# A change to a kernel

A Trainium2 kernel in raw Bass for eight cores. Each change is traced through the code before it is run; then its result is given, and at the end why.

## The inputs

From the reference program:

~~~python
D_MODEL = 1024
BATCH = 8
SEQ = 2048
DEPTH = 1
DEC_BATCH = 128
DEC_SEQ = 1
PAST_LEN = 16384
D_MIX = 2 * D_MODEL
SSD_WIDTH = (3 * D_MIX) // 4
SSD_HEAD_DIM = 64
SSD_HEADS = SSD_WIDTH // SSD_HEAD_DIM
SSD_GROUPS = 4
SSD_HEADS_PER_GROUP = SSD_HEADS // SSD_GROUPS
SSD_STATE = 64
SSD_CONV_W = 4
SSD_CHUNK = 128
CONV_DIM = SSD_WIDTH + 2 * SSD_GROUPS * SSD_STATE
POOL_WIDTH = D_MIX - SSD_WIDTH
POOL_WINDOWS = (2, 4, 8, 16)
POOL_GROUPS = len(POOL_WINDOWS)
POOL_GROUP_DIM = POOL_WIDTH // POOL_GROUPS
POOL_MAX = max(POOL_WINDOWS)
D_FF = 128 * ((8 * D_MODEL // 3 + 127) // 128)
FFN_CONV_W = 3
IN_COLS = SSD_WIDTH + CONV_DIM + SSD_HEADS + POOL_WIDTH
EPS = 1e-6
def setup_inputs(seed: int = 0) -> dict:
    key = jax.random.key(seed)
    ks = jax.random.split(key, 24)
    f32 = jnp.float32
    L = DEPTH
    def nrm(k, shape, scale):
        return jax.random.normal(k, shape, f32) * scale
    dt0 = jnp.exp(jax.random.uniform(ks[10], (L, SSD_HEADS), f32, math.log(1e-3), math.log(1e-1)))
    return {
        "x_prompt": nrm(ks[0], (BATCH, SEQ, D_MODEL), 1.0),
        "x_sample": nrm(ks[1], (DEC_BATCH, DEC_SEQ, D_MODEL), 1.0),
        "state_ssm": nrm(ks[2], (L, DEC_BATCH, SSD_HEADS, SSD_HEAD_DIM, SSD_STATE), 0.1),
        "state_conv": nrm(ks[3], (L, DEC_BATCH, SSD_CONV_W - 1, CONV_DIM), 1.0),
        "state_pool": nrm(ks[4], (L, DEC_BATCH, POOL_MAX - 1, POOL_WIDTH), 1.0),
        "state_ffn_conv": nrm(ks[5], (L, DEC_BATCH, FFN_CONV_W - 1, 2 * D_FF), 1.0),
        "norm1_w": 1.0 + nrm(ks[6], (L, D_MODEL), 0.02),
        "w_in": nrm(ks[7], (L, D_MODEL, IN_COLS), D_MODEL ** -0.5),
        "conv_w": nrm(ks[8], (L, SSD_CONV_W, CONV_DIM), SSD_CONV_W ** -0.5),
        "conv_b": nrm(ks[9], (L, CONV_DIM), 0.02),
        "dt_bias": dt0 + jnp.log(-jnp.expm1(-dt0)),
        "a_log": jnp.log(jax.random.uniform(ks[11], (L, SSD_HEADS), f32, 1.0, 16.0)),
        "d_skip": 1.0 + nrm(ks[12], (L, SSD_HEADS), 0.1),
        "ssd_norm_w": 1.0 + nrm(ks[13], (L, SSD_WIDTH), 0.02),
        "pool_w": nrm(ks[14], (L, POOL_GROUPS, POOL_GROUP_DIM, POOL_GROUP_DIM), POOL_GROUP_DIM ** -0.5),
        "pool_scale": 1.0 + nrm(ks[15], (L, POOL_WIDTH), 0.1),
        "w_out": nrm(ks[16], (L, D_MIX, D_MODEL), D_MIX ** -0.5),
        "norm2_w": 1.0 + nrm(ks[17], (L, D_MODEL), 0.02),
        "w_up": nrm(ks[18], (L, D_MODEL, 2 * D_FF), D_MODEL ** -0.5),
        "ffn_conv_w": nrm(ks[19], (L, FFN_CONV_W, 2 * D_FF), FFN_CONV_W ** -0.5),
        "ffn_conv_b": nrm(ks[20], (L, 2 * D_FF), 0.02),
        "w_down": nrm(ks[21], (L, D_FF, D_MODEL), D_FF ** -0.5),
        "final_norm_w": 1.0 + nrm(ks[22], (D_MODEL,), 0.02),
    }
~~~

## The kernel

This version passes the check below. Parts that the changes do not touch are left out, as marked.

~~~python
import contextlib
import numpy as np
import concourse.bass as bass
import concourse.mybir as mybir
from concourse.bass_utils import run_bass_kernel_spmd
F32 = mybir.dt.float32
BF16 = mybir.dt.bfloat16
AF = mybir.ActivationFunctionType
ALU = mybir.AluOpType
AX = mybir.AxisListType
NCORES = 8
D = 1024
SEQ = 2048
NS = 16
# ... lines 15 to 21 left out
DFF = 2816
# ... lines 23 to 25 left out
T2 = 512
NT1 = SEQ // T1
NT2 = SEQ // T2
NEGBIG = -30000.0
class Signal:
# ... lines 31 to 35 left out
    def did(self, *event):
        self.count += self.step
        self.table[event] = self.count
        return self.sem, self.step
    def after(self, *event):
        return self.sem, self.table.get(event, 1)
    def total(self):
        return self.sem, max(self.table.values(), default=1)
def bc(ap, shape):
    return ap.to_broadcast(list(shape))
def build_pass(table):
# ... lines 47 to 49 left out
    EI, EO = "ExternalInput", "ExternalOutput"
# ... lines 51 to 55 left out
    st_ffn = dram("st_ffn", [NS, 2, 2 * DFF], EI)
# ... lines 57 to 73 left out
    y_p = dram("y_p", [SEQ, D], EO)
    y_s = dram("y_s", [NS, D], EO)
# ... lines 76 to 81 left out
    ffn_p = dram("ffn_p", [2, 2 * DFF], EO)
    ffn_s = dram("ffn_s", [NS, 2, 2 * DFF], EO)
    x2s = dram("x2s", [SEQ + NS, D], "Internal")
# ... lines 85 to 89 left out
    st = contextlib.ExitStack()
    def signal(name, step=1):
        return Signal(nc, st, name, table, step)
    def sb(stack, name, shape, dt=F32):
        return stack.enter_context(nc.sbuf_tensor(name, list(shape), dt))
    ps = st.enter_context(nc.psum_tensor("ps", [128, 8, 512], F32))
    ident = sb(st, "ident", [128, 128])
    identb = sb(st, "identb", [128, 128], BF16)
    tri = sb(st, "tri", [128, 128])
    ones = sb(st, "ones", [128, 128])
    negtri = sb(st, "negtri", [128, 128], BF16)
    tri16 = sb(st, "tri16", [128, 128], BF16)
    vecA = sb(st, "vecA", [128, 112])
    vecB = sb(st, "vecB", [128, 176])
    a_bc = sb(st, "a_bc", [128, H])
    dtb_bc = sb(st, "dtb_bc", [128, H])
# ... lines 106 to 112 stand in the diff
    ssdw = vecA[:, 96:108]
    pscale = vecA[:, 108:112]
    def cw(k, c):
        return vecA[:, 16 + k * 16 + c:17 + k * 16 + c]
    def cb(c):
        return vecA[:, 80 + c:81 + c]
    def fw(k, c):
        return vecB[:, k * 44 + c:k * 44 + c + 1]
    def fb(c):
        return vecB[:, 132 + c:133 + c]
# ... lines 123 to 172 left out
    init_pool = signal("init_pool")
    init_dve = signal("init_dve")
    xin_ld = [signal(f"xin_ld{j}", 16) for j in range(2)]
    xres_ld = [signal(f"xres_ld{j}", 16) for j in range(2)]
    x2_st = [signal(f"x2_st{j}", 16) for j in range(2)]
    chan_bt = signal("chan_bt")
    win_edge = signal("win_edge")
# ... lines 180 to 187 stand in the diff
    f_hn_dve = signal("f_hn_dve")
    up_mm = signal("up_mm")
    up_act = signal("up_act")
    up_dve = signal("up_dve")
    up_pool = signal("up_pool")
    dn_mm = signal("dn_mm")
    dn_act = signal("dn_act")
    dn_dve = signal("dn_dve")
    stf_ld = signal("stf_ld", 16)
    stf_tr = signal("stf_tr")
    stf_dve = signal("stf_dve")
    smp_up_mm = signal("smp_up_mm")
    smp_up_act = signal("smp_up_act")
    smp_up_dve = signal("smp_up_dve")
    row_tr = signal("row_tr")
    row_act = signal("row_act")
    row_st = signal("row_st", 16)
# ... lines 205 to 207 left out
    tail_st = signal("tail_st", 16)
    ws = st.enter_context(contextlib.ExitStack())
    WA = sb(ws, "WA", [128, 8 * INC + 16 * D], BF16)
    w_in_sb = WA[:, 0:8 * INC].rearrange("p (k c) -> p k c", k=8)
    w_out_sb = WA[:, 8 * INC:8 * INC + 16 * D].rearrange("p (k c) -> p k c", k=16)
    pw16 = sb(ws, "pw16", [128, 4, 128], BF16)
    junk = sb(ws, "junk", [128, D], BF16)
# ... lines 215 to 220 stand in the diff
    zs = sb(sst, "zs", [NS, SSDW])
    Rs = sb(sst, "Rs", [128, 16, NS])
    stc_tok = sb(sst, "stc_tok", [48, CONVD])
    stcT = sb(sst, "stcT", [128, 16, NS, 3])
    accs = sb(sst, "accs", [128, 16, NS])
    tmps = sb(sst, "tmps", [128, 16, NS])
    xa_s = sb(sst, "xa_s", [128, 16, NS])
    xbc_tok = sb(sst, "xbc_tok", [NS, CONVD])
    raw_tok = sb(sst, "raw_tok", [NS, CONVD])
    vTs = sb(sst, "vTs", [128, 4, NS])
    v_tok = sb(sst, "v_tok", [NS, POOLW])
    stp_tok = [sb(sst, f"stp_tok{i}", [120, POOLW]) for i in range(2)]
# ... lines 233 to 258 left out
    with nc.Block() as block:
        @block.sync
        def _(e):
            for i, (dst, pieces) in enumerate(vec_pieces):
                if i:
                    e.wait_ge(*vec_tr.after(i - 1))
                r0 = 0
                for src, n in pieces:
                    e.dma_start(out=stage_v[r0:r0 + n, :], in_=src).then_inc(*vec_in[i].did(r0))
# ... lines 268 to 270 left out
            e.dma_start(out=D_bc[:], in_=d_skip.partition_broadcast(128)).then_inc(*bc_in.did("D"))
            e.dma_start(out=fnw_bc[:], in_=final_norm_w.partition_broadcast(128)).then_inc(*bc_in.did("fnw"))
# ... lines 273 to 275 left out
            e.dma_start(out=conv_s[:, 2, :], in_=raw_tok[:]).then_inc(*smp_out.did("conv"))
# ... lines 277 to 290 left out
            e.wait_ge(*spread_st.total())
# ... lines 292 to 310 left out
            e.dma_start(out=x2s[SEQ:SEQ + NS, :], in_=xs_in[:]).then_inc(*smp_out.did("x2"))
            e.wait_ge(*smp_out.total())
            for i in range(3):
                e.wait_ge(*hb_st[i].total())
        @block.gpsimd
        def _(e):
            e.memset(ident[:], 1.0).then_inc(*const_made.did("ident1"))
            e.wait_ge(*const_made.after("ident1"))
            e.affine_select(ident[:], ident[:], [[-1, 128]], ALU.is_equal, 0.0,
                            base=0, channel_multiplier=1).then_inc(*const_made.did("ident"))
# ... lines 321 to 354 left out
        def _(e):
            def rstd(col, n, rows, ev):
# ... lines 357 to 389 left out
            for g in range(4):
                e.wait_ge(*smp_pe.after("pool", g))
                e.activation(ycatTs[:, 12 + g, :], ps[:, 7, 64 + g * NS:64 + (g + 1) * NS], AF.Copy,
                             scale=pscale[:, g:g + 1]).then_inc(*smp_act.did("pool", g))
# ... lines 394 to 401 left out
            for g in range(4):
                if g:
                    e.wait_ge(*smp_act.after("ysq", g - 1))
                e.activation(junk[0:NS, 0:384], y_tok[:, g * 384:(g + 1) * 384], AF.Square,
                             accum_out=ssq4[0:NS, g:g + 1]).then_inc(*smp_act.did("ysq", g))
# ... lines 407 to 409 left out
            for g in range(4):
                e.activation(y_tok[:, g * 384:(g + 1) * 384], y_tok[:, g * 384:(g + 1) * 384], AF.Copy,
                             scale=ssq4[0:NS, g:g + 1]).then_inc(*smp_act.did("yn", g))
# ... lines 413 to 441 left out
            e.tensor_tensor(accs[:], Rs[:], bcw(3), ALU.mult).then_inc(*smp_dve.did("acc", 3))
# ... lines 443 to 447 left out
                e.tensor_tensor(tmps[:], stcT[:, :, :, k], bcw(k), ALU.mult).then_inc(*smp_dve.did("tap", k))
# ... lines 449 to 472 left out
            e.tensor_tensor(Tb[:, 0, :], B_r[:], C_r[:], ALU.mult).then_inc(*smp_dve.did("bc"))
# ... lines 474 to 626 left out
    CBANK = (3, 4, 7)
    SUMS = []
# ... lines 629 to 644 left out
    with nc.Block() as block:
# ... lines 646 to 985 left out
        def _(e):
# ... lines 987 to 993 left out
            for ti in range(NT1):
# ... lines 995 to 1000 left out
                for c in range(16):
                    R = Rst[c % 2]
# ... lines 1003 to 1005 left out
                    e.tensor_copy(R[:, 0:3], halo[:, c, :]).then_inc(*conv_pool.did(ti, c, "load"))
                    e.wait_ge(*conv_act.after(ti, c, "raw"))
                    e.wait_ge(*conv_pool.after(ti, c, "load"))
                    e.tensor_copy(halo[:, c, :], R[:, T1:T1 + 3]).then_inc(*conv_pool.did(ti, c, "save"))
# ... lines 1010 to 1027 left out
        def _(e):
            norm_tile(e, 0)
            for ti in range(NT1):
                for j in range(2):
# ... lines 1032 to 1034 left out
                    e.activation(dt_tok[:, j, :], dt_tok[:, j, :], AF.Ln, bias=1.0,
                                 scale=1.0).then_inc(*dt_act.did(ti, j, "dt"))
# ... lines 1037 to 1046 left out
                for c in range(16):
                    R = Rst[c % 2]
                    accp = ps[:, CBANK[c % 3], 0:T1]
# ... lines 1050 to 1060 left out
                for g in range(4):
                    e.wait_ge(*pool_mm.after(ti, g | 1))
                    e.activation(ycatT[:, 12 + g, :], ps[:, 5 + g // 2, (g % 2) * T1:(g % 2 + 1) * T1], AF.Copy,
                                 scale=pscale[:, g:g + 1]).then_inc(*win_act.did(ti, g))
# ... lines 1065 to 1075 left out
            for q in range(6):
                e.wait_ge(*tail_pe.after("state", q))
                e.activation(ybuf[:, q * 128:(q + 1) * 128], ps[:, q % 2, 0:128], AF.Copy).then_inc(*tail_act.did("state", q))
        @block.vector
        def _(e):
            for h in range(H):
                e.tensor_scalar(Dmat[:, h, :], ident[:], D_bc[:, h:h + 1], None, ALU.mult).then_inc(*init_dve.did(h))
            hn_evict(e, 0, (0, 1))
            for ti in range(NT1):
                for j in range(2):
                    e.wait_ge(*proj_mm.after(ti, "dt", 1))
                    e.tensor_tensor(dt_tok[:, j, :], ps[:, 2, j * 128:j * 128 + H], dtb_bc[:],
                                    ALU.add).then_inc(*dt_dve.did(ti, j))
                for c in range(16):
                    R = Rst[c % 2]
                    accp = ps[:, CBANK[c % 3], 0:T1]
                    e.wait_ge(*conv_act.after(ti, c, "tap"))
                    e.wait_ge(*conv_pool.after(ti, c, "load"))
                    for k in range(3):
                        if k:
                            e.wait_ge(*conv_dve.after(ti, c, k - 1))
                        e.scalar_tensor_tensor(accp, R[:, k:k + T1], cw(k, c), accp,
                                               ALU.mult, ALU.add).then_inc(*conv_dve.did(ti, c, k))
                    if c >= 2:
                        chan_evict(e, ti, c - 2)
                for g in range(4):
                    e.wait_ge(*win_pool.after(ti, "sum", LASTSUM[g]))
# ... lines 1103 to 1106 left out
                    if ti == 0:
# ... lines 1108 to 1111 left out
                        e.tensor_tensor(junkB[:, 0:n], WIN[g][:, 15:15 + n], invc[:, 0:n],
                                        ALU.mult).then_inc(*win_edge.did(g, "mean"))
# ... lines 1114 to 1122 left out
        def _(e):
            hn_transpose(e, 0, (0, 1))
            for ti in range(NT1):
# ... lines 1126 to 1144 left out
                for c in range(16):
                    col = SSDW + c * 128
                    if c >= 3:
                        e.wait_ge(*(chan_act.after(ti, c - 3, "silu")))
# ... lines 1149 to 1164 left out
            for q in range(4):
                if q < 2:
                    e.wait_ge(*ssd_dve.after(NT1 - 1, 1, "state", q))
                else:
                    e.wait_ge(*tail_act.after("conv", q - 2))
                e.wait_ge(*conv_pool.total())
                for i in range(4):
                    t = e.transpose(ps[0:3, 6 + q % 2, i * 128:(i + 1) * 128], halo[:, q * 4 + i, :], ident[:])
                t.then_inc(*tail_pe.did("conv", q))
            e.wait_ge(*tail_act.after("conv", 2))
            for i in range(4):
                t = e.transpose(ps[0:15, 6, i * 128:(i + 1) * 128], V[:, i, T1:T1 + 15], ident[:])
            t.then_inc(*tail_pe.did("pool"))
            for q in range(6):
                e.wait_ge(*(res_dve.after(NT1 - 1, 1, q) if q < 2 else tail_act.after("state", q - 2)))
                e.transpose(ps[:, q % 2, 0:128], H32[:, q * 128:(q + 1) * 128], ident[:]).then_inc(*tail_pe.did("state", q))
    pst.close()
    ws.close()
    fst = contextlib.ExitStack()
    w_up_sb = sb(fst, "w_up_sb", [128, 8, 2 * DFF], BF16)
    w_dn_sb = sb(fst, "w_dn_sb", [128, 22, D], BF16)
# ... lines 1186 to 1348 stand in the diff
            for b, (lo, hi) in enumerate(UPB):
                e.dma_start(out=w_up_sb[:, :, lo * 128:hi * 128],
                            in_=w_up_v[:, :, lo * 128:hi * 128]).then_inc(*w_up_in[b].did())
            for fc in range(22):
                e.dma_start(out=w_dn_sb[:, fc, :], in_=w_down[fc * 128:(fc + 1) * 128, :]).then_inc(*w_dn_in.did(fc))
            e.wait_ge(*halo2_made.after())
            for t in range(NT2):
# ... lines 1356 to 1504 stand in the diff
def build_nc():
    table = {}
    build_pass(table)
    return build_pass(table)
_NC_CACHE = {}
def kernel(x_prompt, x_sample, state_ssm, state_conv, state_pool, state_ffn_conv,
# ... lines 1511 to 1550 left out
    R = res.results
# ... lines 1552 to 1565 left out
~~~

## The check

Each version is built for the chip and then run in the instruction-level simulator with its race detector on. The run must end, and the outputs must be finite and agree with the reference within bounds. A version can fail by a data race, a semaphore race, a deadlock, NaN or inf, wrong values, a read of memory that it has not written, or a refusal by the build. The simulator fills memory that was never written with NaN and refuses most reads of bytes that still belong to an earlier tile.

## Change 1, to the kernel above

~~~diff
--- before.py
+++ after.py
@@ -106,7 +106,6 @@
     D_bc = sb(st, "D_bc", [128, H])
     fnw_bc = sb(st, "fnw_bc", [128, D])
     invc = sb(st, "invc", [128, 16])
-    stage_v = sb(st, "stage_v", [128, 128])
     eps_t = sb(st, "eps_t", [128, 1])
     n1w = vecA[:, 0:8]
     n2w = vecA[:, 8:16]
@@ -180,8 +179,8 @@
     halo2_made = signal("halo2_made")
     w_up_in = [signal(f"w_up_in{i}", 16) for i in range(12)]
     w_dn_in = signal("w_dn_in", 16)
-    xb_ld = [signal(f"xb_ld{j}", 16) for j in range(4)]
-    ag_ld = [signal(f"ag_ld{j}", 16) for j in range(2)]
+    xb_ld = [signal(f"xb_ld{j}", 16) for j in range(2)]
+    xr_ld = [signal(f"xr_ld{j}", 16) for j in range(2)]
     y_st = [signal(f"y_st{j}", 16) for j in range(2)]
     f_norm_act = signal("f_norm_act")
     f_hn_tr = signal("f_hn_tr")
@@ -215,6 +214,7 @@
     ssq = sb(ws, "ssq", [128, 8])
     ssq4 = sb(ws, "ssq4", [128, 4])
     sst = contextlib.ExitStack()
+    stage_v = sb(sst, "stage_v", [128, 128])
     xs_in = sb(sst, "xs_in", [NS, D])
     hnTs = sb(sst, "hnTs", [128, 8, NS], BF16)
     dt_s = sb(sst, "dt_s", [NS, H])
@@ -1186,163 +1186,186 @@
     w_up_v = w_up.rearrange("(k p) c -> p k c", p=128)
     halo2 = sb(fst, "halo2", [128, 44, 2])
     ssq2 = sb(fst, "ssq2", [128, 8])
-    xin2 = [sb(fst, f"xin2_{i}", [128, D]) for i in range(2)]
+    hn2T = sb(fst, "hn2T", [128, 8, T2], BF16)
+    hnS = sb(fst, "hnS", [128, 8, NS], BF16)
+    R = sb(fst, "R", [128, 4, 2 + T2])
+    A = sb(fst, "A", [128, 4, T2])
+    actT = sb(fst, "actT", [128, 22, T2], BF16)
+    actS = sb(fst, "actS", [128, 22, NS], BF16)
+    xb = sb(fst, "xb", [128, 2, D])
+    xr = sb(fst, "xr", [128, 2, D])
+    uraw = sb(fst, "uraw", [128, 44 * NS])
     junk2 = sb(fst, "junk2", [128, D], BF16)
-    hn2T = sb(fst, "hn2T", [128, 8, T2], BF16)
-    RR = sb(fst, "RR", [128, 4, 2 + T2])
-    xb = [xin2[0][:], xin2[1][:], RR[:, 0:2, :].rearrange("p a b -> p (a b)")[:, 0:D],
-          RR[:, 2:4, :].rearrange("p a b -> p (a b)")[:, 0:D]]
-    ag = [sb(fst, f"ag{i}", [128, T2]) for i in range(2)]
-    actT = sb(fst, "actT", [128, 22, T2], BF16)
-    stf_tok = sb(fst, "stf_tok", [32, 4 * 128])
-    stfT = sb(fst, "stfT", [128, 44, NS, 2])
-    uraw = sb(fst, "uraw", [128, 44, NS])
-    rst2 = sb(fst, "rst2", [16, 512])
+    stf_in = xr[:].rearrange("p a b -> p (a b)")[:, 0:11 * 128].rearrange("p (q c) -> p q c", q=11)
+    stfT = xb[:].rearrange("p a b -> p (a b)")[:, 0:44 * NS * 2]
+    stfV = stfT.rearrange("p (c b k) -> p c b k", c=44, b=NS)
+    Aflat = A[:].rearrange("p a b -> p (a b)")
+    SW = 22 * NS
+    accS = [Aflat[:, 0:SW], Aflat[:, SW:2 * SW]]
+    tmpS = Aflat[:, 2 * SW:3 * SW]
+    rows_s = Aflat[:, 3 * SW:3 * SW + 768].rearrange("p (i c) -> p i c", i=6)
+    rows_p = Aflat[:, 3 * SW + 768:3 * SW + 896]
     UPB = []
     for g4 in range(6):
         lo, hi = 4 * g4, min(22, 4 * g4 + 4)
         UPB += [(lo, hi), (22 + lo, 22 + hi)]
     up_block = {cc: b for b, (lo, hi) in enumerate(UPB) for cc in range(lo, hi)}
-    stf_flat = st_ffn.rearrange("b k c -> (b k) c")
-    SMP = NT2
-    def subtiles(t):
-        return [(0, NS)] if t == SMP else [(j, 128) for j in range(4)]
+    LAST = NT2 - 1
+    SJ = 4
+    def norm_blocks(t):
+        return [(j, 128) for j in range(4)] + ([(SJ, NS)] if t == LAST else [])
     def Rt(half, fc):
-        return RR[:, 2 * half + fc % 2, :]
-    def before3(t, fc):
-        return (t, fc - 3) if fc >= 3 else (t - 1, (21, 19, 20)[fc])
-    def half_cols(v, half):
-        return v[:, half * 22:(half + 1) * 22]
+        return R[:, 2 * half + fc % 2, :]
+    def At(half, fc):
+        return A[:, 2 * half + fc % 2, :]
+    def dn_bank(j):
+        return 6 if j % 2 == 0 else 4
+    def c3(v):
+        return v.rearrange("p (c b) -> p c b", c=22)
     with nc.Block() as block:
-        def load_tile(e, t):
-            if t == SMP:
-                for pc in range(11):
-                    if pc:
-                        e.wait_ge(*stf_tr.after(pc - 1))
-                    e.dma_start(out=stf_tok[:], in_=stf_flat[:, pc * 512:(pc + 1) * 512]).then_inc(*stf_ld.did(pc))
-            for j, nr in subtiles(t):
-                if t:
-                    if j < 2:
-                        e.wait_ge(*f_hn_tr.after(t - 1, j, 1))
-                    else:
-                        for fc in (20, 21):
-                            e.wait_ge(*up_dve.after(t - 1, fc, j - 2, 1))
-                            e.wait_ge(*up_pool.after(t - 1, fc, j - 2, "save"))
-                r0 = t * T2 + j * 128
-                e.dma_start(out=xb[j][0:nr, :], in_=x2s[r0:r0 + nr, :]).then_inc(*xb_ld[j].did(t))
-        def store_tile(e, t):
-            for j, nr in subtiles(t):
-                r0 = t * T2 + j * 128
-                for hh in range(2):
-                    if j:
-                        e.wait_ge(*y_st[hh].after(t, j - 1))
-                    elif t < SMP:
-                        e.wait_ge(*up_dve.after(t, 20 + hh, "act"))
-                    else:
-                        e.wait_ge(*(smp_up_dve.after("act") if hh == 0 else y_st[1].after(t - 1, 3)))
-                    e.dma_start(out=ag[hh][0:nr, :], in_=x2s[r0:r0 + nr, hh * 512:(hh + 1) * 512]).then_inc(*ag_ld[hh].did(t, j))
-                for hh in range(2):
-                    e.wait_ge(*dn_dve.after(t, j, hh, "y"))
-                    dst = (y_s if t == SMP else y_p[r0:r0 + nr, :])[:, hh * 512:(hh + 1) * 512]
-                    e.dma_start(out=dst, in_=ag[hh][0:nr, :]).then_inc(*y_st[hh].did(t, j))
-        def norm_rows(e, t):
-            for j, nr in subtiles(t):
-                sq = ssq2[0:nr, j:j + 1]
-                if j:
-                    e.wait_ge(*f_norm_act.after(t, j - 1, "xn"))
-                e.wait_ge(*xb_ld[j].after(t))
-                e.activation(junk2[0:nr, :], xb[j][0:nr, :], AF.Square, accum_out=sq).then_inc(*f_norm_act.did(t, j, "sq"))
-                e.wait_ge(*f_norm_act.after(t, j, "sq"))
-                e.activation(sq, sq, AF.Ln, scale=1.0 / D, bias=eps_t[0:nr, :]).then_inc(*f_norm_act.did(t, j, "ln"))
-                e.wait_ge(*f_norm_act.after(t, j, "ln"))
-                e.activation(sq, sq, AF.Exp, scale=-0.5).then_inc(*f_norm_act.did(t, j, "rstd"))
-                e.wait_ge(*f_norm_act.after(t, j, "rstd"))
-                e.activation(xb[j][0:nr, :], xb[j][0:nr, :], AF.Copy, scale=sq).then_inc(*f_norm_act.did(t, j, "xn"))
+        def load_rows(e, t, j):
+            n = 128 if j < SJ else NS
+            if j >= 2:
+                e.wait_ge(*f_hn_tr.after(t, j - 2, 1))
+            elif t:
+                e.wait_ge(*f_hn_tr.after(t - 1, j + 2, 1))
+            r0 = t * T2 + j * 128
+            e.dma_start(out=xb[0:n, j % 2, :], in_=x2s[r0:r0 + n, :]).then_inc(*xb_ld[j % 2].did(t, j))
+        def load_residual(e, t, j):
+            n = 128 if j < SJ else NS
+            if j >= 2:
+                e.wait_ge(*y_st[j % 2].after(t, j - 2))
+            elif t == LAST:
+                e.wait_ge(*stf_tr.after(10))
+            elif t:
+                e.wait_ge(*y_st[j].after(t - 1, j + 2))
+            r0 = t * T2 + j * 128
+            e.dma_start(out=xr[0:n, j % 2, :], in_=x2s[r0:r0 + n, :]).then_inc(*xr_ld[j % 2].did(t, j))
+        def store_rows(e, t, j):
+            n = 128 if j < SJ else NS
+            r0 = t * T2 + j * 128
+            e.wait_ge(*dn_dve.after(t, j, "y"))
+            e.dma_start(out=y_p[r0:r0 + n, :] if j < SJ else y_s, in_=xr[0:n, j % 2, :]).then_inc(*y_st[j % 2].did(t, j))
+        def norm_rows(e, t, j, n):
+            x, sq = xb[0:n, j % 2, :], ssq2[0:n, j:j + 1]
+            e.wait_ge(*xb_ld[j % 2].after(t, j))
+            e.activation(junk2[0:n, :], x, AF.Square, accum_out=sq).then_inc(*f_norm_act.did(t, j, "sq"))
+            e.wait_ge(*f_norm_act.after(t, j, "sq"))
+            e.activation(sq, sq, AF.Ln, scale=1.0 / D, bias=eps_t[0:n, :]).then_inc(*f_norm_act.did(t, j, "ln"))
+            e.wait_ge(*f_norm_act.after(t, j, "ln"))
+            e.activation(sq, sq, AF.Exp, scale=-0.5).then_inc(*f_norm_act.did(t, j, "rstd"))
+            e.wait_ge(*f_norm_act.after(t, j, "rstd"))
+            e.activation(x, x, AF.Copy, scale=sq).then_inc(*f_norm_act.did(t, j, "xn"))
+        def final_rstd(e, t, j):
+            n = 128 if j < SJ else NS
+            sq = ssq2[0:n, 5 + j % 2:6 + j % 2]
+            e.wait_ge(*dn_dve.after(t, j, "add", 1))
+            e.activation(junk2[0:n, :], xr[0:n, j % 2, :], AF.Square, accum_out=sq).then_inc(*dn_act.did(t, j, "sq"))
+            e.wait_ge(*dn_act.after(t, j, "sq"))
+            e.activation(sq, sq, AF.Ln, scale=1.0 / D, bias=eps_t[0:n, :]).then_inc(*dn_act.did(t, j, "ln"))
+            e.wait_ge(*dn_act.after(t, j, "ln"))
+            e.activation(sq, sq, AF.Exp, scale=-0.5).then_inc(*dn_act.did(t, j, "rstd"))
         def gate_silu(e, t, fc):
             e.wait_ge(*up_dve.after(t, fc, 0, 1))
-            if fc >= 2:
-                e.wait_ge(*up_dve.after(t, fc - 2, "act"))
-            elif t:
-                e.wait_ge(*y_st[fc].after(t - 1, 3))
-            e.activation(ag[fc % 2][:], ps[:, fc % 3, :], AF.Silu).then_inc(*up_act.did(t, fc, "silu"))
-        def final_sq(e, t):
-            for j, nr in subtiles(t):
-                for hh in range(2):
-                    e.wait_ge(*dn_dve.after(t, j, hh, "add"))
-                    if hh:
-                        e.wait_ge(*dn_act.after(t, j, 0))
-                    e.activation(junk2[0:nr, 0:512], ag[hh][0:nr, :], AF.Square,
-                                 accum_out=ssq2[0:nr, 4 + hh:5 + hh]).then_inc(*dn_act.did(t, j, hh))
-                sq = ssq2[0:nr, 6:7]
-                e.wait_ge(*dn_dve.after(t, j, "sum"))
-                e.activation(sq, sq, AF.Ln, scale=1.0 / D, bias=eps_t[0:nr, :]).then_inc(*dn_act.did(t, j, "ln"))
-                e.wait_ge(*dn_act.after(t, j, "ln"))
-                e.activation(sq, sq, AF.Exp, scale=-0.5).then_inc(*dn_act.did(t, j, "rstd"))
+            e.activation(At(0, fc), At(0, fc), AF.Silu).then_inc(*up_act.did(t, fc, "silu"))
         def gate_mult(e, t, fc):
             e.wait_ge(*up_act.after(t, fc, "silu"))
             e.wait_ge(*up_dve.after(t, fc, 1, 1))
-            e.tensor_tensor(actT[:, fc, :], ag[fc % 2][:], ps[:, 3 + fc % 3, :], ALU.mult).then_inc(*up_dve.did(t, fc, "act"))
-        def final_rows(e, t):
-            for j, nr in subtiles(t):
-                for hh in range(2):
-                    e.wait_ge(*ag_ld[hh].after(t, j))
-                    e.wait_ge(*dn_mm.after(t, j, hh))
-                    e.tensor_tensor(ag[hh][0:nr, :], ps[0:nr, 6 + hh, :], ag[hh][0:nr, :],
-                                    ALU.add).then_inc(*dn_dve.did(t, j, hh, "add"))
-                e.wait_ge(*dn_act.after(t, j, 1))
-                e.tensor_tensor(ssq2[0:nr, 6:7], ssq2[0:nr, 4:5], ssq2[0:nr, 5:6], ALU.add).then_inc(*dn_dve.did(t, j, "sum"))
-                e.wait_ge(*dn_act.after(t, j, "rstd"))
-                for hh in range(2):
-                    e.scalar_tensor_tensor(ag[hh][0:nr, :], ag[hh][0:nr, :], ssq2[0:nr, 6:7],
-                                           fnw_bc[0:nr, hh * 512:(hh + 1) * 512], ALU.mult,
-                                           ALU.mult).then_inc(*dn_dve.did(t, j, hh, "y"))
-        def hn_evict2(e, t):
-            for j, nr in subtiles(t):
-                for half in range(2):
-                    e.wait_ge(*f_hn_tr.after(t, j, half))
-                    e.tensor_tensor(hn2T[:, half * 4:half * 4 + 4, j * 128:j * 128 + nr],
-                                    ps[:, 6 + half, 0:4 * nr].rearrange("p (k t) -> p k t", k=4),
-                                    bc(n2w[:, half * 4:half * 4 + 4].unsqueeze(2), [128, 4, nr]),
-                                    ALU.mult).then_inc(*f_hn_dve.did(t, j, half))
-        def hn_transpose2(e, t):
-            for j, nr in subtiles(t):
-                e.wait_ge(*f_norm_act.after(t, j, "xn"))
-                for half in range(2):
-                    if j:
-                        e.wait_ge(*f_hn_dve.after(t, j - 1, half))
-                    elif t:
-                        e.wait_ge(*dn_dve.after(t - 1, 3, half, "add"))
-                    for q in range(4):
-                        kc = half * 4 + q
-                        tr = e.transpose(ps[:, 6 + half, q * nr:(q + 1) * nr], xb[j][0:nr, kc * 128:(kc + 1) * 128],
-                                         ident[0:nr, 0:nr])
-                    tr.then_inc(*f_hn_tr.did(t, j, half))
-        def down(e, t):
-            for j, nr in subtiles(t):
-                for hh in range(2):
-                    if j:
-                        e.wait_ge(*dn_dve.after(t, j - 1, hh, "add"))
-                    else:
-                        e.wait_ge(*f_hn_dve.after(t, 0 if t == SMP else 3, hh))
-                    for fc in range(22):
-                        m = e.matmul(ps[0:nr, 6 + hh, :], actT[:, fc, j * 128:j * 128 + nr], w_dn_sb[:, fc, hh * 512:(hh + 1) * 512],
-                                     start=fc == 0, stop=fc == 21)
-                    m.then_inc(*dn_mm.did(t, j, hh))
+            e.tensor_tensor(actT[:, fc, :], At(0, fc), At(1, fc), ALU.mult).then_inc(*up_dve.did(t, fc, "act"))
+        def tap(e, t, fc, half, k):
+            cc = 22 * half + fc
+            if k == 0:
+                e.wait_ge(*up_act.after(t, fc, half, "tap"))
+                e.wait_ge(*up_pool.after(t, fc, half, "load"))
+            else:
+                e.wait_ge(*up_dve.after(t, fc, half, 0))
+            e.scalar_tensor_tensor(At(half, fc), Rt(half, fc)[:, k:k + T2], fw(k, cc), At(half, fc),
+                                   ALU.mult, ALU.add).then_inc(*up_dve.did(t, fc, half, k))
+        def hn_evict2(e, t, j, n):
+            dst = hn2T[:, :, j * 128:j * 128 + n] if j < SJ else hnS[:]
+            for half in range(2):
+                e.wait_ge(*f_hn_tr.after(t, j, half))
+                e.tensor_tensor(dst[:, half * 4:half * 4 + 4, :],
+                                ps[:, 2 * (j % 2) + half, 0:4 * n].rearrange("p (k t) -> p k t", k=4),
+                                bc(n2w[:, half * 4:half * 4 + 4].unsqueeze(2), [128, 4, n]),
+                                ALU.mult).then_inc(*f_hn_dve.did(t, j, half))
+        def residual_rows(e, t, j):
+            n = 128 if j < SJ else NS
+            e.wait_ge(*xr_ld[j % 2].after(t, j))
+            for hh in range(2):
+                e.wait_ge(*dn_mm.after(t, j, hh))
+                e.tensor_tensor(xr[0:n, j % 2, hh * 512:(hh + 1) * 512], ps[0:n, dn_bank(j) + hh, :],
+                                xr[0:n, j % 2, hh * 512:(hh + 1) * 512], ALU.add).then_inc(*dn_dve.did(t, j, "add", hh))
+        def final_rows(e, t, j):
+            n = 128 if j < SJ else NS
+            e.wait_ge(*dn_act.after(t, j, "rstd"))
+            e.scalar_tensor_tensor(xr[0:n, j % 2, :], xr[0:n, j % 2, :], ssq2[0:n, 5 + j % 2:6 + j % 2], fnw_bc[0:n, :],
+                                   ALU.mult, ALU.mult).then_inc(*dn_dve.did(t, j, "y"))
+        def hn_transpose2(e, t, j, n):
+            e.wait_ge(*f_norm_act.after(t, j, "xn"))
+            for half in range(2):
+                b = 2 * (j % 2) + half
+                if j >= 2:
+                    e.wait_ge(*f_hn_dve.after(t, j - 2, half))
+                elif t:
+                    e.wait_ge(*up_act.after(t - 1, 20 + half, j, "tap"))
+                for q in range(4):
+                    kc = half * 4 + q
+                    tr = e.transpose(ps[:, b, q * n:(q + 1) * n], xb[0:n, j % 2, kc * 128:(kc + 1) * 128], ident[0:n, 0:n])
+                tr.then_inc(*f_hn_tr.did(t, j, half))
+        def down(e, t, j):
+            n = 128 if j < SJ else NS
+            for hh in range(2):
+                b = dn_bank(j) + hh
+                if j >= 2:
+                    e.wait_ge(*dn_dve.after(t, j - 2, "add", hh))
+                elif t == LAST and j == 1:
+                    e.wait_ge(*smp_up_dve.after(hh, "tap", 2))
+                elif t and t < LAST:
+                    e.wait_ge(*dn_dve.after(t - 1, j + 2, "add", hh))
+                if j == SJ:
+                    e.wait_ge(*smp_up_dve.after("act"))
+                for fc in range(22):
+                    if j == 0 and hh == 0 and fc >= 20:
+                        e.wait_ge(*up_dve.after(t, fc, "act"))
+                    m = e.matmul(ps[0:n, b, :], actT[:, fc, j * 128:j * 128 + n] if j < SJ else actS[:, fc, :],
+                                 w_dn_sb[:, fc, hh * 512:(hh + 1) * 512], start=fc == 0, stop=fc == 21)
+                m.then_inc(*dn_mm.did(t, j, hh))
         @block.sync
         def _(e):
-            load_tile(e, 0)
+            for j in range(4):
+                load_rows(e, 0, j)
             for t in range(NT2):
-                load_tile(e, t + 1)
-                store_tile(e, t)
-            store_tile(e, SMP)
-            for r in range(22):
-                e.wait_ge(*row_act.after(r))
-                dst, n = (ffn_s[:, 1, :], NS) if r < 11 else (ffn_p, 2)
-                e.dma_start(out=dst[:, r % 11 * 512:(r % 11 + 1) * 512], in_=rst2[0:n, :]).then_inc(*row_st.did(r))
+                if t < LAST:
+                    load_rows(e, t + 1, 0)
+                    load_rows(e, t + 1, 1)
+                else:
+                    for j in range(2):
+                        e.wait_ge(*y_st[j].after(t - 1, j + 2))
+                    for c in range(4):
+                        e.dma_start(out=stf_in[c * 32:(c + 1) * 32],
+                                    in_=st_ffn.rearrange("b k (q c p) -> c (b k) q p", c=4, p=128)[c]).then_inc(*stf_ld.did(c))
+                load_residual(e, t, 0)
+                load_residual(e, t, 1)
+                for j in range(4):
+                    if t < LAST and j + 2 < len(norm_blocks(t + 1)):
+                        load_rows(e, t + 1, j + 2)
+                    store_rows(e, t, j)
+                    if j < 2 or (t == LAST and j == 2):
+                        load_residual(e, t, j + 2)
+                if t == LAST:
+                    e.wait_ge(*row_act.after("s", 1))
+                    for i in range(6):
+                        n = min(8, 44 - 8 * i)
+                        e.dma_start(out=ffn_s[:, 1, i * 1024:i * 1024 + n * 128].rearrange("b (c p) -> c b p", c=n),
+                                    in_=rows_s[0:n * NS, i, :]).then_inc(*row_st.did(i))
+                    e.wait_ge(*row_act.after("p"))
+                    e.dma_start(out=ffn_p.rearrange("k (c p) -> c k p", c=44), in_=rows_p[0:88, :]).then_inc(*row_st.did("p"))
+                    store_rows(e, t, SJ)
             e.wait_ge(*row_st.total())
             e.wait_ge(*ffn_old_st.total())
-            for hh in range(2):
-                e.wait_ge(*y_st[hh].total())
+            for j in range(2):
+                e.wait_ge(*y_st[j].total())
         @block.gpsimd
         def _(e):
             e.memset(halo2[:], 0.0).then_inc(*halo2_made.did())
@@ -1356,149 +1379,164 @@
                 for fc in range(22):
                     for half in range(2):
                         cc = 22 * half + fc
-                        R = Rt(half, fc)
-                        if fc < 2:
-                            e.wait_ge(*f_hn_tr.after(t, 3, 1))
-                        else:
+                        if fc >= 2:
                             e.wait_ge(*up_dve.after(t, fc - 2, half, 1))
                             e.wait_ge(*up_pool.after(t, fc - 2, half, "save"))
+                        elif t:
+                            e.wait_ge(*up_dve.after(t - 1, 20 + fc, half, 1))
                         if t:
                             e.wait_ge(*up_pool.after(t - 1, fc, half, "save"))
-                        e.tensor_copy(R[:, 0:2], halo2[:, cc, :]).then_inc(*up_pool.did(t, fc, half, "load"))
+                        e.tensor_copy(Rt(half, fc)[:, 0:2], halo2[:, cc, :]).then_inc(*up_pool.did(t, fc, half, "load"))
                         e.wait_ge(*up_act.after(t, fc, half, "raw"))
                         e.wait_ge(*up_pool.after(t, fc, half, "load"))
-                        e.tensor_copy(halo2[:, cc, :], R[:, T2:T2 + 2]).then_inc(*up_pool.did(t, fc, half, "save"))
+                        e.tensor_copy(halo2[:, cc, :], Rt(half, fc)[:, T2:T2 + 2]).then_inc(*up_pool.did(t, fc, half, "save"))
         @block.scalar
         def _(e):
-            norm_rows(e, 0)
+            for j in range(4):
+                norm_rows(e, 0, j, 128)
             for t in range(NT2):
                 for fc in range(22):
                     for half in range(2):
                         cc = 22 * half + fc
-                        accp = ps[:, 3 * half + fc % 3, :]
+                        accp = ps[:, 2 * half + fc % 2, :]
                         e.wait_ge(*up_mm.after(t, fc, half))
-                        if fc >= 2:
-                            e.wait_ge(*up_dve.after(t, fc - 2, half, 1))
-                            e.wait_ge(*up_pool.after(t, fc - 2, half, "save"))
+                        if fc >= 2 or t:
+                            before = (t, fc - 2) if fc >= 2 else (t - 1, 20 + fc)
+                            e.wait_ge(*up_pool.after(*before, half, "save"))
+                            e.wait_ge(*up_dve.after(*before, "act"))
                         e.activation(Rt(half, fc)[:, 2:2 + T2], accp, AF.Copy).then_inc(*up_act.did(t, fc, half, "raw"))
-                        e.activation(accp, accp, AF.Identity, scale=fw(2, cc),
+                        e.activation(At(half, fc), accp, AF.Identity, scale=fw(2, cc),
                                      bias=fb(cc)).then_inc(*up_act.did(t, fc, half, "tap"))
                     if fc:
                         gate_silu(e, t, fc - 1)
                 gate_silu(e, t, 21)
-                norm_rows(e, t + 1)
-                final_sq(e, t)
+                if t < LAST:
+                    norm_rows(e, t + 1, 0, 128)
+                    for j in range(4):
+                        if j < 3:
+                            norm_rows(e, t + 1, j + 1, 128)
+                        elif t + 1 == LAST:
+                            norm_rows(e, t + 1, SJ, NS)
+                        final_rstd(e, t, j)
             for half in range(2):
                 e.wait_ge(*smp_up_mm.after(half))
-                e.activation(half_cols(uraw, half), ps[:, 3 * half, 0:22 * NS].rearrange("p (c b) -> p c b", c=22),
-                             AF.Copy).then_inc(*smp_up_act.did(half))
+                e.activation(uraw[:, half * SW:(half + 1) * SW], ps[:, 4 + half, 0:SW], AF.Copy).then_inc(*smp_up_act.did(half))
             e.wait_ge(*smp_up_dve.after(0, "conv"))
-            e.wait_ge(*y_st[0].after(NT2 - 1, 3))
-            e.activation(ag[0][:, 0:22 * NS], RR[:, 0, 0:22 * NS], AF.Silu).then_inc(*smp_up_act.did("silu"))
-            final_sq(e, SMP)
+            e.activation(accS[0], accS[0], AF.Silu).then_inc(*smp_up_act.did("silu"))
+            final_rstd(e, LAST, 0)
+            for b in range(2):
+                e.wait_ge(*row_tr.after("s", b))
+                w = 512 if b == 0 else 256
+                e.activation(rows_s[:, 4 * b:4 * b + w // 128, :].rearrange("p i c -> p (i c)"), ps[:, b, 0:w],
+                             AF.Copy).then_inc(*row_act.did("s", b))
+            e.wait_ge(*row_tr.after("p"))
+            e.activation(rows_p[0:88, :], ps[0:88, 2, 0:128], AF.Copy).then_inc(*row_act.did("p"))
             e.dma_start(out=ffn_s[:, 0, :], in_=st_ffn[:, 1, :]).then_inc(*ffn_old_st.did())
-            for r in range(22):
-                n = NS if r < 11 else 2
-                e.wait_ge(*row_tr.after(r))
-                if r:
-                    e.wait_ge(*row_st.after(r - 1))
-                e.activation(rst2[0:n, :], ps[0:n, 6 + r % 11 % 2, :], AF.Copy).then_inc(*row_act.did(r))
+            for j in range(1, 5):
+                final_rstd(e, LAST, j)
         @block.vector
         def _(e):
-            hn_evict2(e, 0)
+            for j in range(4):
+                hn_evict2(e, 0, j, 128)
             for t in range(NT2):
+                if t == LAST:
+                    for i in range(3):
+                        w = (512, 512, 384)[i]
+                        e.wait_ge(*stf_tr.after((3, 7, 10)[i]))
+                        e.tensor_copy(stfT[:, i * 512:i * 512 + w], ps[:, 4 + i, 0:w]).then_inc(*stf_dve.did(i))
                 for fc in range(22):
-                    for half in range(2):
-                        cc = 22 * half + fc
-                        accp = ps[:, 3 * half + fc % 3, :]
-                        e.wait_ge(*up_act.after(t, fc, half, "tap"))
-                        e.wait_ge(*up_pool.after(t, fc, half, "load"))
-                        for k in range(2):
-                            if k:
-                                e.wait_ge(*up_dve.after(t, fc, half, 0))
-                            e.scalar_tensor_tensor(accp, Rt(half, fc)[:, k:k + T2], fw(k, cc), accp,
-                                                   ALU.mult, ALU.add).then_inc(*up_dve.did(t, fc, half, k))
+                    tap(e, t, fc, 0, 0)
+                    tap(e, t, fc, 1, 0)
+                    tap(e, t, fc, 0, 1)
+                    tap(e, t, fc, 1, 1)
                     if fc:
                         gate_mult(e, t, fc - 1)
                 gate_mult(e, t, 21)
-                if t == NT2 - 1:
-                    for pc in range(11):
-                        e.wait_ge(*stf_tr.after(pc))
-                        e.tensor_copy(stfT[:, pc * 4:pc * 4 + 4, :, :].rearrange("p c b k -> p c (b k)"),
-                                      ps[:, 4 + pc % 2, 0:128].rearrange("p (c x) -> p c x", c=4)).then_inc(*stf_dve.did(pc))
-                final_rows(e, t)
-                hn_evict2(e, t + 1)
-            e.wait_ge(*up_pool.total())
-            e.wait_ge(*stf_dve.total())
+                if t < LAST:
+                    for j in range(4):
+                        residual_rows(e, t, j)
+                        hn_evict2(e, t + 1, j, 128)
+                        if j == 3 and t + 1 == LAST:
+                            hn_evict2(e, t + 1, SJ, NS)
+                        if j:
+                            final_rows(e, t, j - 1)
+                    final_rows(e, t, 3)
+            e.wait_ge(*up_dve.after(LAST, 21, "act"))
             for half in range(2):
-                src = ps[:, 3 * half, 0:22 * NS].rearrange("p (c b) -> p c b", c=22)
-                acc = RR[:, 2 * half, 0:22 * NS].rearrange("p (c b) -> p c b", c=22)
-                tmp = RR[:, 2 * half + 1, 0:22 * NS].rearrange("p (c b) -> p c b", c=22)
                 def wb(k):
-                    return bc(half_cols(vecB[:, k * 44:(k + 1) * 44], half).unsqueeze(2), [128, 22, NS])
+                    return bc(vecB[:, k * 44 + half * 22:k * 44 + half * 22 + 22].unsqueeze(2), [128, 22, NS])
+                acc = c3(accS[half])
                 e.wait_ge(*smp_up_act.after(half))
-                e.tensor_tensor(acc, src, wb(2), ALU.mult).then_inc(*smp_up_dve.did(half, "tap", 2))
+                e.tensor_tensor(acc, c3(ps[:, 4 + half, 0:SW]), wb(2), ALU.mult).then_inc(*smp_up_dve.did(half, "tap", 2))
                 e.wait_ge(*smp_up_dve.after(half, "tap", 2))
                 e.tensor_tensor(acc, acc, wb(3), ALU.add).then_inc(*smp_up_dve.did(half, "bias"))
                 for k in range(2):
                     e.wait_ge(*smp_up_dve.after(half, "acc" if k else "bias"))
-                    e.tensor_tensor(tmp, half_cols(stfT, half)[:, :, :, k], wb(k), ALU.mult).then_inc(*smp_up_dve.did(half, "tap", k))
+                    e.tensor_tensor(c3(tmpS), stfV[:, half * 22:(half + 1) * 22, :, k], wb(k),
+                                    ALU.mult).then_inc(*smp_up_dve.did(half, "tap", k))
                     e.wait_ge(*smp_up_dve.after(half, "tap", k))
-                    e.tensor_tensor(acc, acc, tmp, ALU.add).then_inc(*smp_up_dve.did(*((half, "acc") if k == 0 else (half, "conv"))))
+                    e.tensor_tensor(acc, acc, c3(tmpS), ALU.add).then_inc(*smp_up_dve.did(*((half, "acc") if k == 0 else (half, "conv"))))
+            residual_rows(e, LAST, 0)
             e.wait_ge(*smp_up_act.after("silu"))
             e.wait_ge(*smp_up_dve.after(1, "conv"))
-            e.tensor_tensor(actT[:, :, 0:NS], ag[0][:, 0:22 * NS].rearrange("p (c b) -> p c b", c=22),
-                            RR[:, 2, 0:22 * NS].rearrange("p (c b) -> p c b", c=22), ALU.mult).then_inc(*smp_up_dve.did("act"))
-            final_rows(e, SMP)
+            e.tensor_tensor(actS[:].rearrange("p c b -> p (c b)"), accS[0], accS[1], ALU.mult).then_inc(*smp_up_dve.did("act"))
+            for j in range(1, 5):
+                residual_rows(e, LAST, j)
+                final_rows(e, LAST, j - 1)
+            final_rows(e, LAST, SJ)
         @block.tensor
         def _(e):
-            hn_transpose2(e, 0)
+            for j in range(4):
+                hn_transpose2(e, 0, j, 128)
             for t in range(NT2):
+                if t == LAST:
+                    e.wait_ge(*stf_ld.total())
+                    for q in range(11):
+                        if q % 4 == 0:
+                            e.wait_ge(*dn_dve.after(t - 1, 2 if q == 8 else 3, "add", q // 4 % 2))
+                        e.transpose(ps[:, 4 + q // 4, q % 4 * 128:(q % 4 + 1) * 128], stf_in[:, q, :],
+                                    ident[:]).then_inc(*stf_tr.did(q))
+                    e.wait_ge(*f_hn_dve.after(t, SJ, 1))
                 e.wait_ge(*f_hn_dve.after(t, 3, 1))
                 for fc in range(22):
                     for half in range(2):
                         cc = 22 * half + fc
                         if t == 0:
                             e.wait_ge(*w_up_in[up_block[cc]].after())
-                        if t or fc >= 3:
-                            if half == 0:
-                                e.wait_ge(*up_act.after(*before3(t, fc), "silu"))
-                            else:
-                                e.wait_ge(*up_dve.after(*before3(t, fc), "act"))
+                        if fc >= 2:
+                            e.wait_ge(*up_act.after(t, fc - 2, half, "tap"))
                         for kc in range(8):
-                            m = e.matmul(ps[:, 3 * half + fc % 3, :], w_up_sb[:, kc, cc * 128:(cc + 1) * 128], hn2T[:, kc, :],
+                            m = e.matmul(ps[:, 2 * half + fc % 2, :], w_up_sb[:, kc, cc * 128:(cc + 1) * 128], hn2T[:, kc, :],
                                          start=kc == 0, stop=kc == 7)
                         m.then_inc(*up_mm.did(t, fc, half))
-                if t == NT2 - 1:
-                    for pc in range(11):
-                        e.wait_ge(*stf_ld.after(pc))
-                        e.wait_ge(*(stf_dve.after(pc - 2) if pc >= 2 else up_dve.after(t, 19 + pc, "act")))
-                        for q in range(4):
-                            tr = e.transpose(ps[:, 4 + pc % 2, q * 32:(q + 1) * 32], stf_tok[0:32, q * 128:(q + 1) * 128],
-                                             ident[0:32, 0:32])
-                        tr.then_inc(*stf_tr.did(pc))
+                    if t == LAST:
+                        if fc == 0:
+                            e.wait_ge(*stf_dve.total())
+                        for half in range(2):
+                            cc = 22 * half + fc
+                            for kc in range(8):
+                                m = e.matmul(ps[:, 4 + half, fc * NS:(fc + 1) * NS], w_up_sb[:, kc, cc * 128:(cc + 1) * 128],
+                                             hnS[:, kc, :], start=kc == 0, stop=kc == 7)
+                            if fc == 21:
+                                m.then_inc(*smp_up_mm.did(half))
                 if t == 0:
                     e.wait_ge(*w_dn_in.total())
-                e.wait_ge(*up_dve.after(t, 21, "act"))
-                down(e, t)
-                hn_transpose2(e, t + 1)
-            e.wait_ge(*f_hn_dve.after(SMP, 0, 1))
-            e.wait_ge(*up_act.after(NT2 - 1, 21, "silu"))
-            for half in range(2):
-                for fc in range(22):
-                    cc = 22 * half + fc
-                    for kc in range(8):
-                        m = e.matmul(ps[:, 3 * half, fc * NS:(fc + 1) * NS], w_up_sb[:, kc, cc * 128:(cc + 1) * 128],
-                                     hn2T[:, kc, 0:NS], start=kc == 0, stop=kc == 7)
-                m.then_inc(*smp_up_mm.did(half))
-            e.wait_ge(*smp_up_dve.after("act"))
-            down(e, SMP)
-            for r in range(22):
-                n, src = (NS, uraw) if r < 11 else (2, halo2)
-                e.wait_ge(*(dn_dve.after(SMP, 0, r, "add") if r < 2 else row_act.after(r - 2 if r % 11 >= 2 else r - 1)))
-                for q in range(4):
-                    tr = e.transpose(ps[0:n, 6 + r % 11 % 2, q * 128:(q + 1) * 128], src[:, r % 11 * 4 + q, :], ident[:])
-                tr.then_inc(*row_tr.did(r))
+                for j in range(4):
+                    down(e, t, j)
+                    if t < LAST:
+                        hn_transpose2(e, t + 1, j, 128)
+                        if j == 3 and t + 1 == LAST:
+                            hn_transpose2(e, t + 1, SJ, NS)
+                    elif j == 0:
+                        e.wait_ge(*smp_up_act.after(1))
+                        for i in range(6):
+                            w = min(128, 44 * NS - i * 128)
+                            tr = e.transpose(ps[0:w, i // 4, i % 4 * 128:(i % 4 + 1) * 128], uraw[:, i * 128:i * 128 + w], ident[:])
+                            if i in (3, 5):
+                                tr.then_inc(*row_tr.did("s", i // 4))
+                        e.wait_ge(*up_pool.total())
+                        e.transpose(ps[0:88, 2, 0:128], halo2[:].rearrange("p c k -> p (c k)"), ident[:]).then_inc(*row_tr.did("p"))
+            down(e, LAST, SJ)
     fst.close()
     st.close()
     return nc
~~~

### Trace

1. The hunks, in order.
- `stage_v` [128,128] moves from `st` to `sst`.
- `xb_ld` shrinks from 4 to 2 signals, and `xr_ld` (2) replaces `ag_ld`.
- Buffers of the last block: new `hnS`, `R`, `A`, `actS`, `xb`, `xr`; `stf_in` lies on `xr`, `stfT` on `xb`, and `accS`, `tmpS`, `rows_s`, `rows_p` on `A`.
- Helpers: up products use banks 0-3, down uses 6,7 (even j) and 4,5 (odd j), transposes use 0-3. The sample rows become j=4 of tile 3 (`SJ`).
- sync: loads, stores and the `ffn_s`/`ffn_p` stores are rewritten.
- gpsimd: the halo waits change.
- scalar, vector, tensor: taps accumulate in SBUF `A`, down interleaves with the next tile's transposes, and the sample products join the last up loop.

2. Space. The `fst` bytes per partition are 90112 + 45056 + 352 + 32 + 8192 + 256 + 8224 + 8192 + 22528 + 704 + 8192 + 8192 + 2816 + 2048 = 204896. The printed `st` tensors without `stage_v`, with H=24, are 2304 + 448 + 704 + 288 + 4096 + 64 + 4 = 7908. The total is 212804 against about 208 KiB. It fits with next to nothing to spare, and would not with the old 512 of `stage_v`. Lines 123 to 172 could hold another persistent tensor, but nothing printed shows one. The printed use of `stage_v` is in the first block, while `sst` serves.

3. Loads of `xb`. Load (t,2) waits for `f_hn_tr.after(t, 0, 1)`, and load (t+1,0) for `f_hn_tr.after(t, 2, 1)`. Each slot is therefore released by its last transpose. With t=2, `j + 2 < 5` loads j=2,3,4 of tile 3. Each semaphore has one DMA in flight, since the transpose follows `xn`, which follows the earlier load. Closed.

4. Does the down phase deadlock? For t=0, vector runs residual(0), evict(1,0), residual(1), evict(1,1), final(0), residual(2). Residual(2) needs the load that sync issues after store(0), which needs final(0), already earlier. Scalar runs norm(1,0), norm(1,1), rstd(0,0), norm(1,2). Norm(1,2) needs a load that waits only for transpose (1,0). For t=2, load (3,4) is issued before store (2,2), so evict(3,4) ahead of final(2,2) closes no cycle.

5. Banks. Transpose (t,j) with j<2 writes bank 2j+half and waits for `up_act.after(t - 1, 20 + half, j, "tap")`. Up bank 2j+half last served half j at fc=20+half, so the key matches. Up matmuls of the next tile wait for `f_hn_dve.after(t, 3, 1)`, and in tile 3 for `SJ` as well. The state transposes into banks 4,5,6 wait for add(3,0), add(3,1) and add(2,0), the right readers. Bank 7 in tile 3 is covered because the add(3,1) count lies beyond add(2,1). Bank 4+hh in `down(LAST,1)` waits for the sample `"tap", 2`, which itself follows scalar's copy of that bank. Closed.

6. State layout. Partition c*32+b*2+k and piece q give column q*128+c*32+b*2+k = (4q+c)*32+2b+k, which is what `stfV` reads. The `stfT` write into `xb` follows vector's waits for every tile-3 transpose. The removed `stf_dve.total()` wait on vector is replaced by a path: tensor waits for `stf_dve.total()`, then posts `smp_up_mm`, scalar posts `smp_up_act`, and vector waits for it. Closed.

7. `R` and `A` reuse. At fc=2 scalar waits for `up_dve.after(t, 0, "act")`. Vector's gate_mult(0) comes after the taps of fc=1 and needs silu(0), which scalar issued in iteration 1. No cycle arises, and that count also covers the readers of `R`. In tile 3 `accS` waits for act(21). `rows_s` follows `smp_up_dve.after(0, "conv")`, hence act(21) too.

8. Scratch. `junk2` lost the `xn` wait between rows, but each Square is followed by scalar's own wait for `"sq"`. Columns 5 and 6 of `ssq2` are rewritten only after an add that follows the final_rows of j-2. Closed.

9. `actT` in `down`. The old tensor code had `e.wait_ge(*up_dve.after(t, 21, "act"))` before all of `down`. The new code waits only inside: `if j == 0 and hh == 0 and fc >= 20: e.wait_ge(*up_dve.after(t, fc, "act"))`. Are slices fc=0 to 19 already ordered when tensor reaches j=0, hh=0? The only such path is the up loop's `up_act.after(t, fc - 2, half, "tap")`.

10. By hand: at fc=21, half 1, the last up wait is for tap(t,19,1). Scalar, before the raw copy and tap of fc=19, waits with `before = (t, 17)`, that is `up_dve.after(t, 17, "act")`. So tensor knows of act(0) to act(17). Act(18) needs silu(18), which scalar issues after tap(19,1) by `gate_silu(e, t, fc - 1)`. Act(19) needs silu(19), after tap(20). Neither is implied by any count tensor has seen.

11. Do other tensor waits close this? At t=0, `w_dn_in.total()` speaks only of weights. At t=1,2 the bank wait is `dn_dve.after(t - 1, 2, "add", hh)`, of the tile before. In tile 3, `stf_dve.total()` is at fc=0, and `down(LAST,0)` has no bank wait. The wait for act(20) stands after the matmuls of fc=18 and fc=19 in the queue. Thus tensor's reads of `actT[:, 18, 0:128]` and `actT[:, 19, 0:128]` are unordered with vector's gate_mult writes. The engines synchronize only through semaphores, as the Trainium skill's architecture page states. The matmuls of fc=0 to 17 delay the reads in time, but a delay is not an order. This is a read-after-write race, already in tile 0, and present in all four tiles.

12. Remaining places. For hh=1 and j=1 to 3 the act(21) wait has passed. `actS` has its own wait. The `ffn_s` store pairs a [c,b,p] destination with a [n*NS,128] source. Element counts agree (8*16*128), but the shapes differ, and whether the builder takes that is not shown. The copy of bank 1 columns 128:256 also reads partitions 64 to 127, which older matmuls wrote; those bytes are not stored, because n=4 gives 64 rows.

13. Weighing. The `actT` gap at fc=18 and 19 is present on every schedule as a missing order, and tile 0 meets it first. Stale or never-written data would appear only on an unlucky schedule, while the race detector needs only the missing order. The tight space and the store shapes are lesser doubts. The forecast is a data race between vector's gate product and tensor's down matmul.

Verdict before the run: it fails with a data race (chance of passing: 8 in 100).

### Result

The version failed with a data race.

~~~text
RaceCondition: Single-core race (core 0)
READ(actT) without proper synchronization with prior op WRITE(actT) which is DVE instruction #1476, but this READ is only synchronized with DVE instructions through #1471.
Prior Instruction I-17074 : DVE TensorTensor out=[dt.bfloat16@actT_set+9216:[[11264, 128], [1, 512]]] in=[dt.float32@A_set:[[2048, 128], [1, 512]], dt.float32@A_set+1024:[[2048, 128], [1, 512]]] op=AluOpType.mult  update:S[up_dve]++1
Current Instruction I-18665 :  PE Matmult out=[dt.float32@ps_set+3072:[[4096, 128], [1, 512]]] in=[dt.bfloat16@w_dn_sb_set+18432:[[22528, 128], [1, 512]], dt.bfloat16@actT_set+9216:[[11264, 128], [1, 128]]] start_tensor_calc=False stop_tensor_calc=False tile_size=(128, 128) tile_position=(0, 0) 
~~~

## Trying a fix

Steps 9 to 11 found this fault. `actT_set+9216` is 18*512, slice fc=18; `ps_set+3072` is bank 6, so j=0, hh=0. DVE #1471 is act(17), and #1476, five later, is act(18). The repair must order slices 18 and 19 too.

~~~diff
--- before.py
+++ after.py
@@ -1327,5 +1327,5 @@
                     e.wait_ge(*smp_up_dve.after("act"))
                 for fc in range(22):
-                    if j == 0 and hh == 0 and fc >= 20:
+                    if j == 0 and hh == 0 and fc >= 18:
                         e.wait_ge(*up_dve.after(t, fc, "act"))
                     m = e.matmul(ps[0:n, b, :], actT[:, fc, j * 128:j * 128 + n] if j < SJ else actS[:, fc, :],
~~~

Slices 0 to 17 are ordered by the up loop; 18 to 21 each now wait for their own product before the first down pass, and later passes follow act(21). Vector's products need only taps and silus whose up matmuls tensor has already issued, so no cycle arises. No memory or count changes. The remaining risk is a later fault, mainly in the rewritten sample tail, whose bank and overlay waits check out by hand. Chance of passing: 88 in 100.

The patched version passed the check.

The run confirms that the waits now cover what the down matmul reads, and that no second fault in the sample tail stops this check; the patched version was not run on a chip. The patch cures the fault: at j=0, hh=0 slices 18 and 19 now wait for their own products. It adds no wait on slices already ordered and keeps the interleaved down phase.

## Why change 1 failed

The deciding rule is that, with no barrier between, an engine knows of another's write only through a chain of semaphore waits. The Trainium skill's architecture page calls unsynchronized concurrent access to the same memory a real hazard, so a chip could multiply stale `actT` data when vector lags; not run. Before the change, `e.wait_ge(*up_dve.after(t, 21, "act"))` stood ahead of `down(e, t)` and covered every slice.

The trace in hindsight. The forecast before the run was right, by the right cause; steps 9 to 11 decided it. The run's message shows slice 18; that slice 19 was open too rests on the code. The space sums recount to 204896, 7908 and 212804, leaving next to nothing. The pass of the patched version settles, for build and simulator, the open doubts of steps 2 and 12: the space with lines 123 to 172 left out, and the shapes of the `ffn_s` store. Neither is a fault.

To carry over. When one wait for a whole buffer is replaced by waits on its last slices, work out the exact count that the consumer already holds through other engines, and check that the first explicit wait comes no later than the first slice that this count does not cover.
